# A change to a kernel

A Trainium2 kernel in raw Bass. Each change is traced through the code before it is run; then its result is given, and at the end why.

## The inputs

From the reference program:

~~~python
D_MODEL = 1024
BATCH = 1
SEQ = 512
DEPTH = 1
DEC_BATCH = 8
DEC_SEQ = 8
PAST_LEN = 4096
PAGE_SIZE = 128
POOL_WIDTH = D_MODEL // 2
POOL_WINDOWS = (2, 4, 8, 16)
N_POOL_GROUPS = len(POOL_WINDOWS)
POOL_GROUP = POOL_WIDTH // N_POOL_GROUPS
POOL_HIST = max(POOL_WINDOWS) - 1
N_HEADS = 8
HEAD_DIM = 64
ATTN_WIDTH = N_HEADS * HEAD_DIM
MOBA_BLOCK = 256
MOBA_TOPK = 3
Q_BLOCK = 128
ATTN_SCALE = HEAD_DIM ** -0.5
MIX_IN = POOL_WIDTH + 3 * ATTN_WIDTH
MIX_WIDTH = POOL_WIDTH + ATTN_WIDTH
N_GROUPS = 4
EXPERTS_PER_GROUP = 8
N_EXPERTS = N_GROUPS * EXPERTS_PER_GROUP
EXPERT_TOPK = 2
D_FF_EXPERT = D_MODEL // 2
ROW_BLOCK = 128
EPS = 1e-6
kernel_name = 'hymba_pool_moba_hmoe_step'
_drawn_inputs = setup_inputs
def setup_inputs(seed: int = 0) -> dict:
    key = jax.random.key(seed)
    ks = jax.random.split(key, 32)
    f32 = jnp.float32
    D = D_MODEL
    n_pages = PAST_LEN // PAGE_SIZE
    n_used = DEC_BATCH * n_pages
    n_phys = n_used + max(1, n_used // 4)
    def nrm(k, shape, scale):
        return jax.random.normal(k, shape, f32) * scale
    return {
        'x_prompt': nrm(ks[0], (BATCH, SEQ, D), 1.0),
        'x_sample': nrm(ks[1], (DEC_BATCH, DEC_SEQ, D), 1.0),
        'cache_k': nrm(ks[2], (DEPTH, n_phys, PAGE_SIZE, N_HEADS, HEAD_DIM), 1.0),
        'cache_v': nrm(ks[3], (DEPTH, n_phys, PAGE_SIZE, N_HEADS, HEAD_DIM), 1.0),
        'state_pool': nrm(ks[4], (DEPTH, DEC_BATCH, POOL_HIST, POOL_WIDTH), 1.0),
        'page_table': jax.random.permutation(ks[5], n_phys)[:n_used].reshape(DEC_BATCH, n_pages).astype(jnp.int32),
        'c_prompt': nrm(ks[6], (BATCH, D), 1.0),
        'c_sample': nrm(ks[7], (DEC_BATCH, D), 1.0),
        'w_ada': nrm(ks[8], (DEPTH, D, 6 * D), 0.5 * D ** -0.5),
        'b_ada': nrm(ks[9], (DEPTH, 6 * D), 0.01),
        'g_attn_norm': 1.0 + nrm(ks[10], (DEPTH, D), 0.02),
        'w_in': nrm(ks[11], (DEPTH, D, MIX_IN), D ** -0.5),
        'g_q': 1.0 + nrm(ks[12], (DEPTH, HEAD_DIM), 0.02),
        'g_k': 1.0 + nrm(ks[13], (DEPTH, HEAD_DIM), 0.02),
        'w_pool': nrm(ks[14], (DEPTH, N_POOL_GROUPS, POOL_GROUP, POOL_GROUP), POOL_GROUP ** -0.5),
        'pool_scale': 1.0 + nrm(ks[15], (DEPTH, POOL_WIDTH), 0.02),
        'w_out': nrm(ks[16], (DEPTH, MIX_WIDTH, D), MIX_WIDTH ** -0.5),
        'g_ffn_norm': 1.0 + nrm(ks[17], (DEPTH, D), 0.02),
        'w_group': nrm(ks[18], (DEPTH, D, N_GROUPS), D ** -0.5),
        'b_group': nrm(ks[19], (DEPTH, N_GROUPS), 0.01),
        'w_expert': nrm(ks[20], (DEPTH, D, N_EXPERTS), D ** -0.5),
        'b_expert': nrm(ks[21], (DEPTH, N_EXPERTS), 0.01),
        'w_gate': nrm(ks[22], (DEPTH, N_EXPERTS, D, D_FF_EXPERT), D ** -0.5),
        'w_up': nrm(ks[23], (DEPTH, N_EXPERTS, D, D_FF_EXPERT), D ** -0.5),
        'w_down': nrm(ks[24], (DEPTH, N_EXPERTS, D_FF_EXPERT, D), D_FF_EXPERT ** -0.5),
    }
def setup_inputs(seed=0):
    import zlib
    import numpy as np
    out = dict(_drawn_inputs(seed))
    spreads = {}
    factors = {'cache_v': 3.164,
     'b_ada': 3.716,
     'g_attn_norm': 2.992,
     'g_q': 8.0,
     'g_k': 2.809,
     'pool_scale': 8.0,
     'g_ffn_norm': 5.665,
     'b_group': 8.0,
     'b_expert': 31.433}
    for name, (base, spread) in spreads.items():
        noise = np.random.default_rng([zlib.crc32(name.encode()), seed]).standard_normal(out[name].shape)
        drawn = base * np.exp(spread * noise) if base else spread * noise
        out[name] = jnp.asarray(drawn.astype(out[name].dtype))
    for name, factor in factors.items():
        out[name] = (out[name] * factor).astype(out[name].dtype)
    return out
~~~

## The kernel

This version passes the check below. Parts that the changes do not touch are left out, as marked.

~~~python
import concourse.bass as bass
from concourse import mybir
from contextlib import ExitStack
import numpy as np
D = 1024
NP, NB, NQ = 512, 8, 8
NS = NB * NQ
NT = NP + NS
KT = D // 128
NSEQ = 1 + NB
PW, AW, HD, NH = 512, 512, 64, 8
HIST = 15
PAST, PAGE, BLK, TOPK = 4096, 128, 256, 3
# ... lines 14 to 25 left out
U = 4096
US = HIST + NQ
# ... lines 28 to 38 left out
def build_kernel(nc, d, o):
# ... lines 40 to 43 left out
    with ctx:
        def sb(name, shape, dt=f32):
            return ctx.enter_context(nc.sbuf_tensor(name, shape, dt))
        def sem(name):
            return ctx.enter_context(nc.semaphore(name))
        ring = sb("ring", [128, 6 * U])
        wbuf = sb("wbuf", [128, U])
        xP = wbuf[:, :].rearrange("p (k t) -> p k t", k=KT)
# ... lines 52 to 55 left out
        hP, hS = sb("hP", [128, KT, NP]), sb("hS", [128, KT, NS])
        mP, mS = hP, hS
        qP, kP = sb("qP", [128, 4, NP]), sb("kP", [128, 4, NP])
        vP = sb("vP", [128, NP // 128, AW])
        qS, kS = sb("qS", [128, 4, NS]), sb("kS", [128, 4, NS])
        vS = sb("vS", [128, AW])
        modT = sb("modT", [128, 6 * KT, NSEQ])
        big = sb("big", [128, PAST + 128 + 33 * 64])
        L = big[:, 0:PAST + 128]
# ... lines 65 to 70 left out
        cst = sb("cst", [128, CW])
        C = {n: cst[:, a:a + w] for n, (a, w) in CL.items()}
# ... lines 73 to 79 stand in the diff
        g1, g2 = gcols[:, 0:KT], gcols[:, KT:2 * KT]
        gq, gk = gcols[:, 2 * KT:2 * KT + 1], gcols[:, 2 * KT + 1:2 * KT + 2]
# ... lines 82 to 90 left out
        qst = part[:, 0:256].rearrange("p (s j c) -> p s j c", s=2, j=4)
        wrt = uxr[:, 1536:1536 + KT * 64].rearrange("p (k n) -> p k n", k=KT)
# ... lines 93 to 98 stand in the diff
        win1, win2 = (vP[:, :, :].rearrange("p a b -> p (a b)")[:, i * UW:(i + 1) * UW] for i in range(2))
# ... lines 100 to 108 left out
        B = [ctx.enter_context(nc.psum_tensor(f"bank{i}", [128, 512], f32)) for i in range(8)]
        h2d = nc.dram_tensor("h2d", (2 * NT, 512), f32, kind="Internal").ap()
        y2 = nc.dram_tensor("y2", (4 * NT, 512), f32, kind="Internal").ap()
        s = {n: sem(n) for n in (
            "small", "x_in", "filled", "wpool_in", "zeroed", "silu", "ada_part", "ada_copied", "ada_cols",
# ... lines 114 to 120 stand in the diff
            "routeS", "routeS_copied", "route_scoresS", "h_scaled2", "h2_ready", "h2_turn",
# ... lines 122 to 125 left out
        slot_full = [sem(f"slot_full{i}") for i in range(6)]
# ... lines 127 to 130 left out
        e_full = [[sem(f"e_full{p}{i}") for i in range(3)] for p in range(2)]
        slot = [ring[:, i * U:(i + 1) * U].rearrange("p (k n) -> p k n", k=KT) for i in range(6)]
        win_slot = (4, 5, 2, 3)
# ... lines 134 to 142 left out
        wo = [ring[:, i * U:(i + 1) * U].rearrange("p (k n) -> p k n", k=4) for i in (4, 3)]
        eslot = [[ring[:, i * U:(i + 1) * U] for i in three] for three in ((1, 2, 0), (5, 3, 4))]
        def chain(eng, sm, start=0):
            n = [0]
            def then(ins):
                n[0] += 1
                ins.then_inc(sm, 1)
                eng.wait_ge(sm, start + n[0])
# ... lines 151 to 222 left out
        def sp_pages(ap):
            return nc.values_load_multi_w_load_instructions(
# ... lines 225 to 235 stand in the diff
        def _(sp):
            sp.sem_inc(s["kv_used"], KVS)
            sp.dma_start(cT.rearrange("p (k s) -> p k s", s=NSEQ), d["cT"].rearrange("(k p) s -> p k s", p=128)).then_inc(s["small"], 16)
# ... lines 239 to 243 left out
            w_ada, w_in = d["w_ada"], d["w_in"]
# ... lines 245 to 263 left out
            def pair_loads(pr):
                for y in range(4 * NCH):
# ... lines 266 to 282 left out
                    if x == 21:
                        sp.wait_ge(s["tails_staged"], 5)
                        sp.dma_start(o["poolS"], tails).then_inc(s["stored"], 16)
# ... lines 286 to 304 stand in the diff
            wg, wu, wd = d["w_gate"], d["w_up"], d["w_down"]
            def load_expert(e, p, blk=None):
                for i, w in enumerate((wg, wu, wd)):
                    if blk is not None:
# ... lines 309 to 325 stand in the diff
            sp.wait_ge(s["count_ready"], 1)
# ... lines 327 to 475 left out
        pieces = [(qS[:, :, :].rearrange("p j t -> p (j t)"), 0), (kS[:, :, :].rearrange("p j t -> p (j t)"), 1)]
        pieces += [(qP[:, m, :], 0) for m in range(4)] + [(kP[:, m, :], 1) for m in range(4)]
# ... lines 478 to 498 stand in the diff
            act.wait_ge(s["zeroed"], 3)
            act.activation(scT[:, 0:KT * NSEQ], cT, ACT.Silu).then_inc(s["silu"], 1)
# ... lines 501 to 508 left out
            def head_square(i):
                x = pieces[i][0]
                act.activation(hsq[i][:, 0:x.shape[1]], x, ACT.Square).then_inc(s["hsq"], 1)
            def head_root(i):
                w = pieces[i][0].shape[1]
# ... lines 514 to 528 stand in the diff
                act.wait_ge(s["o_sum"], pr + 1)
# ... lines 530 to 564 left out
                act.activation(On, B[4][:, 0:256], ACT.Copy, scale=rinv).then_inc(s["o_scaled"], 1)
                act.wait_ge(s["oT"], pr + 1)
                act.sem_inc(s["settle"], 1)
                oT = B[2][:, 256:512].rearrange("p (s j c) -> p j s c", s=2, c=32)
                for h in range(2):
# ... lines 570 to 575 stand in the diff
                    for h in range(2):
                        act.activation(late_parts[h], B[7][:, 256 * h:256 * h + 256], ACT.Copy).then_inc(s["ada_copied"], 1)
# ... lines 578 to 588 stand in the diff
                        head_square(i)
                if x - 1 in ypool_at:
                    g = ypool_at[x - 1]
                    act.wait_ge(s["ypool"], g + 1)
                    act.activation(mP[:, g, :], B[5 + g % 2][:, :], ACT.Copy, scale=pscale[:, g:g + 1])
                    act.activation(mS[:, g, :], B[7 - 4 * (g % 2)][:, 0:NS], ACT.Copy, scale=pscale[:, g:g + 1])\
                        .then_inc(s["ypool_out"], 1)
                if x - 1 in z_at:
                    i, m = z_at[x - 1]
                    act.wait_ge(s["zP"], 4 * i + m + 1)
                    if (i, m) == (3, 0):
                        act.wait_ge(s["normed"], 6)
                    dst = (uX[:, m, HIST:HIST + NP], qP[:, m, :], kP[:, m, :], vP[:, m, :])[i]
# ... lines 602 to 609 stand in the diff
# ... lines 610 to 612 left out
# ... lines 613 to 620 stand in the diff
                        turned_out_p(x - 2)
                    if x % 2 == 0 and 0 <= x // 2 - 2 < 16:
                        e = x // 2 - 2
                        j, i = pairs[e]
                        act.wait_ge(s["p_valued"], e + 1)
                        act.activation(mP[:, 4 + j, 128 * i:128 * i + 128], B[3][:, 128:256], ACT.Copy).then_inc(s["p_stored"], 1)
                    if x % 2 == 0 and x // 2 < 16:
                        e = x // 2
                        w = 128 * (pairs[e][1] + 1)
                        for h in range(2):
                            z = 6 * (e % 2) + h
                            act.wait_ge(s["p_neg"], 2 * e + h + 1)
                            act.activation(plog[e % 2][h][:, 0:w], plog[e % 2][h][:, 0:w], ACT.Exp, bias=pst[:, z:z + 1],
                                           accum_out=pst[:, z + 2:z + 3]).then_inc(s["p_exp"], 1)
                if g in square2_at:
                    m = square2_at[g]
                    act.wait_ge(s["res1"], KT + m + 1)
                    if m >= 2:
                        act.wait_ge(s["sq_summed"], m - 1)
                    act.activation(sqt[m % 2], xP[:, m, :], ACT.Square).then_inc(s["squared2"], 1)
# ... lines 641 to 648 stand in the diff
            act.wait_ge(s["res1S"], 2)
            act.wait_ge(s["stored"], 5 * 16)
# ... lines 651 to 672 left out
# ... lines 673 to 678 stand in the diff
            act.activation(XT[0], B[0][:, :], ACT.Copy).then_inc(s["xT_ready"], 1)
# ... lines 680 to 695 left out
        def _(dve):
# ... lines 697 to 700 left out
            def ada_add(u, bank):
                dve.wait_ge(s["ada_cols"], u + 1)
                dve.tensor_tensor(modT[:, 4 * u:4 * u + 4, :], bank[:, 0:4 * NSEQ].rearrange("p (c s) -> p c s", s=NSEQ),
                                  bcol[:, 4 * u:4 * u + 4].unsqueeze(2).to_broadcast([128, 4, NSEQ]), ALU.add)\
                    .then_inc(s["ada_done"], 1)
            for u in range(4):
                ada_add(u, B[2 + u % 2])
            dve.wait_ge(s["ada_done"], 6)
# ... lines 709 to 734 stand in the diff
            nb = C["newbias"].rearrange("p (b t) -> p b t", b=NB // 2)
            def dve_pair(pr, point):
# ... lines 737 to 744 left out
                def new_keys():
                    dve.wait_ge(s["new_scored"], pr + 1)
                    dve.wait_ge(s["newT"], pr + 1)
                    dve.tensor_tensor_reduce(L[:, PAST:PAST + NS], B[3][:, 0:NS], nb[:, ds(pr, 1), :].rearrange("p a t -> p (a t)"),
                                             1.0, FLOOR, ALU.add, ALU.max, nmax).then_inc(s["new_out"], 1)
# ... lines 750 to 758 stand in the diff
# ... lines 759 to 805 left out
            def beside(x):
                if x in cols_at:
                    ada_add(4 + cols_at[x], B[7])
                if x in pool_at:
# ... lines 810 to 820 stand in the diff
                    for h in range(2):
                        lgt, z = plog[e % 2][h][:, 0:w], 6 * (e % 2) + h
                        if x % 2 == 0:
# ... lines 824 to 828 left out
                            dve.wait_ge(s["p_logits"], 2 * e + h + 1)
                            dve.tensor_reduce(pst[:, z:z + 1], lgt, AX.X, ALU.max, negate=True).then_inc(s["p_neg"], 1)
                        else:
                            dve.wait_ge(s["p_exp"], 2 * e + h + 1)
# ... lines 833 to 847 stand in the diff
                    dve.scalar_tensor_tensor(xP[:, m, :], B[5 + m % 2][:, :], modT[:, 2 * KT + m, 0:1], xP[:, m, :],
                                             ALU.mult, ALU.add).then_inc(s["res1"], 1)
                if g in sum2_at:
# ... lines 851 to 854 left out
                    else:
# ... lines 856 to 861 stand in the diff
# ... lines 862 to 864 left out
                if g in (124, 125):
# ... lines 866 to 868 left out
# ... lines 869 to 877 stand in the diff
# ... lines 878 to 1000 left out
            dve.tensor_tensor(blks[:, :, 2, :].rearrange("p (t k) b -> p t k b", k=2),
# ... lines 1002 to 1007 stand in the diff
# ... lines 1008 to 1028 left out
            def join_sample(f, bank, need):
# ... lines 1030 to 1032 left out
                then(dve.tensor_tensor(
                    add, bank.rearrange("p k (b q) -> p k b q", b=NB),
# ... lines 1035 to 1040 stand in the diff
                    dve.wait_ge(s["c_turned"], 2 * c + h + 1)
                    dve.scalar_tensor_tensor(xP[:, k, :], join_bank[c][h][:, :], modT[:, 5 * KT + k, 0:1], xP[:, k, :],
# ... lines 1043 to 1048 left out
            for t in range(TT):
                if t < TT - 1:
                    combine(t + 1)
                for f in range(2):
                    dve.wait_ge(s["c_turned"], NJ + 2 * t + f + 1)
                    bank = B[2 * (t % 2) + f]
# ... lines 1055 to 1063 left out
        def _(pe):
            pe.sem_inc(s["ada_done"], 2)
# ... lines 1066 to 1069 left out
            pe.sem_inc(s["newT"], 1)
            pe.sem_inc(s["o_sum"], 1)
            pe.sem_inc(s["o_scaled"], 1)
            pe.sem_inc(s["oT_out"], 1)
# ... lines 1074 to 1077 left out
            def ada_part(bank, w):
                for k in range(KT):
                    j = k % 4
                    last = pe.matmul(bank[32 * j:32 * j + 32, :], scT[:, NSEQ * k:NSEQ * k + 32], w[:, k, :], start=k < 4, stop=k >= 4)
                last.then_inc(s["ada_part"], 1)
# ... lines 1083 to 1095 left out
            def pool_tile(m, bank, k):
                return pe.matmul(bank[:, :], slot[4][:, k, 128 * m:128 * m + 128], hP[:, k, :], start=k == 0, stop=k == KT - 1)
            pe.wait_ge(s["h_scaled"], 1)
            pe.wait_ge(slot_full[4], 16)
            for k in range(KT):
# ... lines 1101 to 1122 stand in the diff
                if i in (5, 8, 9):
                    pe.wait_ge(s["hroot"], 8 if i > 5 else 4)
                if i in (4, 7):
# ... lines 1126 to 1143 stand in the diff
                            last = pe.matmul(B[3][32 * j:32 * j + 32, 0:NS], qst[:, i, j, :], kS[:, j, :], start=i == 0, stop=i == 1)
                    last.then_inc(s["new_scored"], 1)
# ... lines 1146 to 1151 stand in the diff
                    for i in range(2):
# ... lines 1153 to 1198 left out
                last.then_inc(s["o_sum"], 1)
                pe.wait_ge(s["o_scaled"], pr + 2)
                pe.transpose(B[2][:, 256:384], On[:, 0:128], C["ident"])
# ... lines 1202 to 1207 stand in the diff
                    for i in range(4):
                        last = pe.matmul(B[7][:, NSEQ * i:NSEQ * (i + 1)], late_parts[i // 2][:, 128 * (i % 2):128 * (i % 2) + 128],
                                         C["sel"], start=True, stop=True)
                    last.then_inc(s["ada_cols"], 1)
                if x in late_at:
# ... lines 1213 to 1215 left out
                    if j == 0:
                        pe.wait_ge(s["zP_out"], 1)
                    if j == 4:
                        pe.wait_ge(s["hroot"], 6)
                    if j == 6:
# ... lines 1221 to 1228 stand in the diff
                    g = ypool_at[x]
                    if g == 0:
# ... lines 1231 to 1237 stand in the diff
                    pe.matmul(B[7 - 4 * (g % 2)][:, 0:NS], wpool[:, g, :], uxs[:, g, :, HIST:US], start=True, stop=True)\
                        .then_inc(s["ypool"], 1)
                if x in z_at:
                    i, m = z_at[x]
                    if m == 0 and i:
                        pe.wait_ge(s["zP_out"], 4 * i)
# ... lines 1244 to 1248 left out
                    for k in range(KT):
# ... lines 1250 to 1252 left out
                        else:
# ... lines 1254 to 1262 stand in the diff
                pe.wait_ge(s["p_prob"], f + 1)
                if f:
                    pe.wait_ge(s["p_turned_out"], f)
                for t in range(i + 1):
# ... lines 1267 to 1274 stand in the diff
                        e = x // 2 - 2
                        j, i = pairs[e]
                        pe.wait_ge(s["p_turned_out"], 2 * e + 2)
                        pe.wait_ge(s["new_out"], g // 32 + 1)
# ... lines 1279 to 1286 left out
                    if x % 2 == 0 and x // 2 < 16:
                        e = x // 2
                        j, i = pairs[e]
# ... lines 1290 to 1314 stand in the diff
                    pe.wait_ge(s["res1"], KT + max(m - 1, 0))
# ... lines 1316 to 1325 left out
                if g == 123:
# ... lines 1327 to 1329 left out
                                      start=k == 0, stop=False)
# ... lines 1331 to 1338 stand in the diff
                    last = pe.matmul(B[7][64 * h:64 * h + 64, :], mS[:, k, :], wo[1][:, k - 4, 512 * h:512 * h + 512],
# ... lines 1340 to 1377 left out
            pe.wait_ge(s["hot"], 1)
# ... lines 1379 to 1384 stand in the diff
                        last = pe.matmul(bank[64 * h:64 * h + 64, 0:MAXBLK], rows[:, x, :], blks[:, x, c, :],
                                         start=x == 0, stop=x == 2 * TT - 1)
# ... lines 1387 to 1392 stand in the diff
            list_sum(B[3], 2).then_inc(s["weights_summed"], 1)
            def turn_rows(p):
                for c in range(4):
                    last = pe.transpose(B[0][:, 128 * c:128 * c + 128], Xg[p][:, 128 * c:128 * c + 128], C["ident"])
                last.then_inc(s["x_turned"], 1)
            pe.wait_ge(gathered[0], 16)
            turn_rows(0)
            def pe_expert(i, p):
                xv = XT[p].rearrange("q (c h r) -> q c h r", c=4, h=2)
                pe.wait_ge(s["xT_ready"], 2 * i + p + 1)
                for w in range(2):
                    pe.wait_ge(e_full[p][w], 16 * i + 16)
# ... lines 1405 to 1509 left out
    gq, gk = (_np.concatenate([a[n][0], a[n][0]])[:, None] for n in ("g_q", "g_k"))
# ... lines 1511 to 1519 left out
        "w_ada": units(a["w_ada"][0]), "w_in": units(a["w_in"][0]), "w_out": tiles(a["w_out"][0].reshape(2, 512, D)), "w_pool": a["w_pool"][0],
# ... lines 1521 to 1539 left out
~~~

## The check

Each version is built for the chip and then run in the instruction-level simulator with its race detector on. The run must end, and the outputs must be finite and agree with the reference within bounds. A version can fail by a data race, a semaphore race, a deadlock, NaN or inf, wrong values, a read of memory that it has not written, or a refusal by the build. The simulator fills memory that was never written with NaN and refuses most reads of bytes that still belong to an earlier tile.

## Change 1, to the kernel above

~~~diff
--- before.py
+++ after.py
@@ -73,7 +73,7 @@
         ones = sb("ones", [128, 128])
         cT = big[:, 6150:6150 + KT * NSEQ]
         tblS = sb("tblS", [128, 2, MAXBLK + 3], u32)
-        scT = tblS[:, :, :].rearrange("p h b -> p (h b)")[:, 0:96].bitcast(f32)
+        scT = sb("scT", [128, 96])
         part = sb("part", [128, 512])
         coef = part[:, 256:256 + KT * NSEQ].rearrange("p (k s) -> p k s", s=NSEQ)
         gcols = sb("gcols", [128, 2 * KT + 2 + 4 + 6 * KT])
@@ -93,6 +93,7 @@
         brt = uxr[:, 2048:2084]
         zr, halves = uxr[:, 2176:2176 + NT], uxr[:, 2176 + NT:2212 + NT]
         late_parts = [part[:, 256:512], mS[:, 0:4, :].rearrange("p k t -> p (k t)")]
+        last_parts = [hP[:, 5, 256 * h:256 * h + 256] for h in range(2)]
         wpool = hP[:, 4, :].rearrange("p (g n) -> p g n", g=4)
         hist = big[:, 5640:5640 + 4 * NB * HIST].rearrange("p (g b t) -> p g b t", g=4, b=NB)
         tails = vP[:, :, :].rearrange("p a b -> p (a b)")[:, 2 * UW:2 * UW + 4 * NSEQ * HIST]
@@ -114,7 +115,7 @@
             "ada_done", "squared", "sums", "rooted", "h_scaled", "h_ready", "zP", "zS", "zS_copied", "zS_turned", "zP_out", "zS_out",
             "placed", "tails_staged", "hsq", "hsum", "hroot", "normed", "pooled", "ypool", "ypool_out",
             "q_staged", "new_scored", "new_out", "kv_used", "s_out", "g_summed", "exp_bias", "probs", "turned", "turned_out",
-            "newT", "newT_out", "o_sum", "rinv_ready", "o_scaled", "oT", "oT_out", "x_back",
+            "newT", "newT_out", "o_sum", "rinv_ready", "o_scaled", "oT", "oT_out", "x_back", "xP_back",
             "p_scores", "p_logits", "p_neg", "p_exp", "p_prob", "p_turned", "p_turned_out", "p_out", "p_valued", "p_stored",
             "wo_full0", "wo_full1", "mixP", "mixS", "mixS_copied", "mixS_turned", "res1", "res1S", "squared2",
             "sq_summed", "sums2", "rooted2", "rms_spread", "rms_out", "sqS_done", "sumS_ready", "sumS_out", "rootS", "h2S_ready",
@@ -225,11 +226,11 @@
                 ap, engines=(mybir.EngineType.SP,), min_val=0, max_val=d["v"].shape[0] - 1,
                 skip_runtime_bounds_check_because="a page table names pages of the pool")[1]
         uxs = uX[:, :, HIST + NP:UW].rearrange("p g (b t) -> p g b t", b=NB)
-        late_load = (10, 19, 26, 28, 35, 37, 44, 55)
-        late_slot = (4, 4, 5, 4, 5, 4, 5, 5)
-        late_nth = (2, 3, 2, 4, 3, 5, 4, 5)
-        late_before = (0, 1, 0, 2, 3, 4, 5, 7)
-        late_at = {13: 0, 22: 1, 29: 2, 31: 3, 38: 4, 40: 5, 49: 6, 57: 7}
+        late_load = (10, 19, 24, 28, 37, 41)
+        late_slot = (4, 4, 5, 4, 5, 4)
+        late_nth = (2, 3, 2, 4, 3, 5)
+        late_before = (0, 1, 0, 2, 3, 4)
+        late_at = {14: 0, 23: 1, 28: 2, 32: 3, 41: 4, 45: 5}
         cols_at = {g + 1: j for g, j in late_at.items()}
         block = ctx.enter_context(nc.Block())
         @block.sync
@@ -286,19 +287,19 @@
                     if x == 66:
                         sp.wait_ge(s["normed"], 10)
                         sp.dma_start(ring[:, 4 * U:5 * U], d["w_out"][0]).then_inc(s["wo_full0"], 16)
-                    if x == 67:
-                        sp.dma_start(wbuf[:, :], d["xP"]).then_inc(s["x_back"], 16)
-                    if x == 69:
+                    if x == 68:
+                        sp.dma_start(wbuf[:, :], d["xP"]).then_inc(s["xP_back"], 16)
+                    if x == 74:
                         sp.wait_ge(s["ypool_out"], 4)
                         sp.dma_start(uxr[:, NT:NT + KT * NS], d["xS"]).then_inc(s["x_back"], 16)
                         sp.dma_start(uxr[:, 1536:1536 + KT * 64], d["w_route"]).then_inc(s["x_back"], 16)
                         sp.dma_start(brt, d["b_route"]).then_inc(s["x_back"], 16)
-                    if x == 72:
+                    if x == 84:
                         sp.dma_start(o["kT"].rearrange("(j p) t -> p j t", p=128)[:, :, 0:NP], kP[:, :, :]).then_inc(s["stored"], 16)
-                    if x == 75:
+                    if x == 88:
                         sp.wait_ge(s["zP_out"], 16)
                         sp.dma_start(o["v"][0:NP, :].rearrange("(r p) n -> p r n", p=128), vP[:, :, :]).then_inc(s["stored"], 16)
-                    if x == 80:
+                    if x == 96:
                         sp.dma_start(ring[:, 3 * U:4 * U], d["w_out"][1]).then_inc(s["wo_full1"], 16)
             for pr in range(NB // 2):
                 pair_loads(pr)
@@ -309,17 +310,21 @@
                         sp.wait_ge(s[("gate_done", "gate_up", "down")[i]], blk + 1)
                     sp.dma_start(eslot[p][i], w[ds(e, 1), :, :].rearrange("a q n -> (a q) n")).then_inc(e_full[p][i], 16)
             sp.wait_ge(s["p_stored"], 16)
-            sp.dma_start(eslot[1][0], wg[1]).then_inc(e_full[1][0], 16)
+            sp.dma_start(ring[:, 5 * U:6 * U], w_ada[10]).then_inc(slot_full[5], 16)
             for i, w in enumerate((wg, wu, wd)):
                 sp.wait_ge(s["kv_used"], 2 * NCH * NB + 2 * i + 2)
                 sp.dma_start(eslot[0][i], w[0]).then_inc(e_full[0][i], 16)
             sp.wait_ge(s["mixP"], 2 * KT)
             sp.wait_ge(s["mixS"], 1)
-            sp.dma_start(eslot[1][1], wu[1]).then_inc(e_full[1][1], 16)
+            sp.dma_start(ring[:, 3 * U:4 * U], w_ada[11]).then_inc(slot_full[3], 16)
             sp.dma_start(eslot[1][2], wd[1]).then_inc(e_full[1][2], 16)
             sp.wait_ge(s["zeroed"], 5)
             sp.dma_start(y2.rearrange("(p j) n -> p j n", p=128), zeros.unsqueeze(1).to_broadcast([128, 4 * NT // 128, 512]))\
                 .then_inc(s["filled"], 16)
+            sp.wait_ge(s["ada_part"], 11)
+            sp.dma_start(eslot[1][0], wg[1]).then_inc(e_full[1][0], 16)
+            sp.wait_ge(s["ada_part"], 12)
+            sp.dma_start(eslot[1][1], wu[1]).then_inc(e_full[1][1], 16)
             with sp.Fori(1, NE // 2 - 1) as i:
                 for p in range(2):
                     load_expert(2 * i + p, p, 2 * i + p - 2)
@@ -478,21 +483,31 @@
         hsq = [vP[:, 0, 0:256], vP[:, 1, 0:256]] + [vP[:, m, :] for m in range(4)]
         hsq += [ring[:, 4 * U + 512 * m:4 * U + 512 * (m + 1)] for m in range(4)]
         hrt = [vP[:, 2, 0:256], vP[:, 3, 0:256]] + hsq[2:]
-        square_at = {30: (2, 3), 34: (4, 5), 42: (6, 7), 44: (8, 9)}
-        sum_at = {32: (2, 3), 36: (4, 5), 46: (6, 7), 48: (8, 9)}
-        root_at = {33: (2, 3), 37: (4, 5), 47: (6, 7), 49: (8, 9)}
-        norm_at = {40: 2, 41: 3, 42: 4, 43: 5, 56: 6, 57: 7, 58: 8, 59: 9}
+        square_at = {28: (2, 3), 32: (4, 5), 46: (6, 7), 48: (8, 9)}
+        sum_at = {30: (2, 3), 34: (4, 5), 50: (6, 7), 52: (8, 9)}
+        root_at = {31: (2, 3), 35: (4, 5), 51: (6, 7), 53: (8, 9)}
+        norm_at = {38: 2, 39: 3, 40: 4, 41: 5, 55: 6, 56: 7, 57: 8, 58: 9}
         hbank = [B[3], B[2], B[5], B[3], B[7], B[3], B[5], B[7], B[5], B[3]]
         pool_at = {16: 0, 18: 1, 20: 2, 24: 3}
         pairs = [(j, i) for j in range(4) for i in range(4)]
         zbank = [B[6], B[5], B[6], B[5]]
-        z_at = {1: (0, 2), 4: (0, 3), 7: (1, 0), 11: (1, 1), 15: (1, 2), 20: (1, 3), 27: (2, 0), 34: (2, 1),
-                36: (2, 2), 39: (2, 3), 44: (3, 0), 50: (3, 1), 53: (3, 2), 55: (3, 3)}
-        ypool_at = {59: 0, 60: 1, 61: 2, 62: 3}
-        lower_at = {71: 0, 75: 1, 79: 2, 83: 3, 87: 4, 91: 5, 95: 6, 99: 7}
-        mix_at = {101: 0, 104: 1, 107: 2, 111: 3, 113: 4, 115: 5, 117: 6, 119: 7}
-        square2_at = {g + 1: m for g, m in mix_at.items()}
-        sum2_at = {103: 0, 106: 1, 109: 2, 113: 3, 115: 4, 117: 5, 119: 6, 120: 7}
+        z_at = {1: (0, 2), 3: (0, 3), 6: (1, 0), 11: (1, 1), 15: (1, 2), 17: (1, 3), 26: (2, 0), 35: (2, 1),
+                37: (2, 2), 39: (2, 3), 47: (3, 0), 55: (3, 1), 58: (3, 2), 59: (3, 3)}
+        ypool_at = {63: 0, 64: 1, 65: 2, 66: 3}
+        step_at = {g: x for x, g in enumerate((68, 69, 70, 71, 72, 73, 74, 75, 76, 77, 78, 80, 81, 82, 83, 84, 86, 87, 88, 89, 90,
+                                               91, 92, 93, 95, 96, 97, 99, 100, 101, 102, 103, 104, 105, 106))}
+        lower_at = {73: (0,), 75: (1,), 77: (2,), 79: (3, 4), 96: (5,), 99: (6,), 103: (7,)}
+        mix_at = {107: (0,), 109: (1,), 110: (2,), 111: (3, 4), 113: (5,), 116: (6,), 119: (7,)}
+        square2_at = {108: 0, 110: 1, 111: 2, 112: 3, 113: 4, 114: 5, 117: 6, 120: 7}
+        sum2_at = {110: 0, 112: 1, 113: 2, 114: 3, 115: 4, 116: 5, 118: 6, 120: 7}
+        def scored_by(g):
+            return 2 * sum(1 for h, x in step_at.items() if h <= g and x % 2 == 0 and x < 32)
+        def valued_by(g):
+            return sum(1 for h, x in step_at.items() if h <= g and x % 2 == 0 and x >= 4)
+        def lowered_by(g):
+            return sum(len(ms) for h, ms in lower_at.items() if h <= g)
+        def head_sums_by(g):
+            return 2 + 2 * sum(1 for h in sum_at if h <= g)
         @block.scalar
         def _(act):
             act.wait_ge(s["small"], 64)
@@ -514,15 +529,12 @@
                 act.wait_ge(s["hsum"], i + 1)
                 act.activation(hrt[i][:, 0:w], hbank[i][:, 0:w], ACT.Sqrt, scale=1.0 / HD, bias=C["eps"])\
                     .then_inc(s["hroot"], 1)
+            act.wait_ge(s["zS_out"], 1)
+            head_square(0)
+            head_root(0)
             act.wait_ge(s["zS_out"], 4)
+            head_square(1)
             act.wait_ge(s["placed"], 4)
-            head_square(0)
-            head_square(1)
-            head_root(0)
-            head_root(1)
-            act.wait_ge(s["normed"], 2)
-            act.dma_start(o["kT"].rearrange("(j p) t -> p j t", p=128)[:, :, NP:NT], kS[:, :, :]).then_inc(s["stored"], 16)
-            act.dma_start(o["v"][NP:NT, :], vS[0:NS, :]).then_inc(s["stored"], 16)
             act.wait_ge(s["zP"], 2)
             act.activation(uX[:, 1, HIST:HIST + NP], B[4][:, :], ACT.Copy).then_inc(s["zP_out"], 1)
             def act_pair(pr, point):
@@ -570,6 +582,12 @@
                     act.activation(mS[64 * h:64 * h + 64, 4:8, 2 * NQ * pr:2 * NQ * (pr + 1)].rearrange("p j (s q) -> p j s q", s=2),
                                    oT[64 * h:64 * h + 64, :, :, NQ * h:NQ * h + NQ], ACT.Copy).then_inc(s["oT_out"], 1)
             def projected_out(x):
+                if x == 0:
+                    head_root(1)
+                if x == 4:
+                    act.wait_ge(s["normed"], 2)
+                    act.dma_start(o["kT"].rearrange("(j p) t -> p j t", p=128)[:, :, NP:NT], kS[:, :, :]).then_inc(s["stored"], 16)
+                    act.dma_start(o["v"][NP:NT, :], vS[0:NS, :]).then_inc(s["stored"], 16)
                 if x in late_at:
                     j = late_at[x]
                     act.wait_ge(s["ada_part"], 5 + j)
@@ -578,11 +596,11 @@
                 for i in root_at.get(x, ()):
                     head_root(i)
                 if x in square_at:
-                    if x == 30:
+                    if 2 in square_at[x]:
                         act.wait_ge(s["pooled"], 4)
                         act.wait_ge(s["stored"], 3 * 16)
                         act.wait_ge(s["zP_out"], 8)
-                    if x == 42:
+                    if 6 in square_at[x]:
                         act.wait_ge(s["ada_part"], 4 + 6)
                         act.wait_ge(s["zP_out"], 12)
                     for i in square_at[x]:
@@ -602,8 +620,6 @@
                     act.activation(dst, zbank[m][:, :], ACT.Copy).then_inc(s["zP_out"], 1)
                     if (i, m) == (3, 3):
                         act.dma_start(wpool, d["w_pool"].rearrange("g p n -> p g n")).then_inc(s["wpool_in"], 16)
-            for pr in range(2):
-                act_pair(pr, projected_out)
             def turned_out_p(f):
                 e, h = divmod(f, 2)
                 i = pairs[e][1]
@@ -613,8 +629,8 @@
                 act.activation(pPT[e % 2][h][:, 0:i + 1, :], B[7][:, 0:128 * (i + 1)].rearrange("p (t q) -> p t q", q=128),
                                ACT.Copy).then_inc(s["p_turned_out"], 1)
             def prompt_out(g):
-                x = g - 64
-                if x <= 34:
+                if g in step_at:
+                    x = step_at[g]
                     if x % 2 == 0 and 0 <= x // 2 - 1 < 16:
                         turned_out_p(x - 2)
                     if x % 2 and 0 <= x // 2 - 1 < 16:
@@ -641,8 +657,11 @@
                 if g == 122:
                     act.wait_ge(s["sums2"], 1)
                     act.activation(rms2[:, :], B[2][:, 0:4], ACT.Sqrt, scale=1.0 / D, bias=C["eps"]).then_inc(s["rooted2"], 1)
-            for pr in range(2, 4):
-                act_pair(pr, prompt_out)
+            def beside(g):
+                projected_out(g)
+                prompt_out(g)
+            for pr in range(4):
+                act_pair(pr, beside)
             act.activation(rms2[:, 0:1], rms2[:, 1:2], ACT.Sqrt)
             act.wait_ge(s["mixS"], 1)
             act.activation(zoS, B[7][:, :], ACT.Copy).then_inc(s["mixS_copied"], 1)
@@ -673,6 +692,10 @@
             act.activation(gexp, gexp, ACT.Exp).then_inc(s["g_exp"], 1)
             act.wait_ge(s["g_exp_in"], 2)
             act.activation(eex, edif, ACT.Exp).then_inc(s["g_exp"], 1)
+            for j, halves_ in ((6, late_parts), (7, last_parts)):
+                act.wait_ge(s["ada_part"], 5 + j)
+                for h in range(2):
+                    act.activation(halves_[h], (B[6], B[2])[j - 6][:, 256 * h:256 * h + 256], ACT.Copy).then_inc(s["ada_copied"], 1)
             act.wait_ge(s["count_ready"], 1)
             n_pair = act.value_load(nint[0:1, 0:1], min_val=NE // 2, max_val=MAXBLK // 2)
             act.wait_ge(s["x_turned"], 1)
@@ -709,26 +732,26 @@
             norm_coef(dve, then, g1, 1)
             norm_scale(dve, then, s["h_scaled"], rstd[:, 0:NP], rstd[:, NP:NT], 0)
             dve.wait_ge(s["h_scaled"], 1 + KT)
-            for n_ in range(2):
+            then(dve.tensor_scalar(gq, gq, HD ** -0.5, None, ALU.mult))
+            then(dve.memset(qst, 0.0))
+            then(dve.memset(L[:, PAST:PAST + 128], 0.0))
+            def z_copied(n_):
                 dve.wait_ge(s["zS"], n_ + 1)
                 dve.tensor_copy(zst[n_], B[5 + n_][:, :]).then_inc(s["zS_copied"], 1)
-            dve.tensor_copy(vS[0:NS, :], B[6][0:NS, :]).then_inc(s["zS_out"], 1)
-            for n_, dst in enumerate((qS, kS)):
+            def z_turned(n_):
                 dve.wait_ge(s["zS_turned"], n_ + 1)
-                zt = B[n_][:, :].rearrange("p (c h t) -> p c h t", c=4, h=2)
-                if n_ == 0:
-                    dve.tensor_copy(uxs[:, :, :, HIST:US], zt[:, :, 0, :].rearrange("p c (b q) -> p c b q", b=NB))\
-                        .then_inc(s["zS_out"], 1)
-                dve.tensor_copy(dst[:, :, :], zt[:, :, 1, :]).then_inc(s["zS_out"], 1)
-            then(dve.tensor_scalar(gq, gq, HD ** -0.5, None, ALU.mult))
+                return B[n_][:, :].rearrange("p (c h t) -> p c h t", c=4, h=2)
+            z_copied(0)
+            zt = z_turned(0)
+            dve.tensor_copy(qS[:, :, :], zt[:, :, 1, :]).then_inc(s["zS_out"], 1)
+            dve.tensor_copy(uxs[:, :, :, HIST:US], zt[:, :, 0, :].rearrange("p c (b q) -> p c b q", b=NB)).then_inc(s["zS_out"], 1)
             def head_norm(i):
                 x, which = pieces[i]
                 r = hrt[i][:, 0:x.shape[1]]
                 dve.wait_ge(s["hroot"], i + 1)
                 then(dve.reciprocal(r, r))
                 dve.scalar_tensor_tensor(x, x, (gq, gk)[which], r, ALU.mult, ALU.mult).then_inc(s["normed"], 1)
-            then(dve.memset(qst, 0.0))
-            then(dve.memset(L[:, PAST:PAST + 128], 0.0))
+            dve.wait_ge(s["zS_out"], 1)
             head_norm(0)
             dve.wait_ge(s["normed"], 1)
             PER = 10
@@ -750,9 +773,14 @@
                 if pr:
                     new_keys()
                 else:
-                    head_norm(1)
+                    z_copied(1)
+                    dve.tensor_copy(vS[0:NS, :], B[6][0:NS, :]).then_inc(s["zS_out"], 1)
+                    dve.tensor_copy(kS[:, :, :], z_turned(1)[:, :, 1, :]).then_inc(s["zS_out"], 1)
                 dve.wait_ge(s["turned"], 8 * pr + 1)
                 for c in range(NCH):
+                    if c == 1 and pr == 0:
+                        dve.wait_ge(s["zS_out"], 4)
+                        head_norm(1)
                     if c == 2 and pr == 0:
                         new_keys()
                     point(32 * pr + 2 * c)
@@ -810,11 +838,11 @@
                     pooling(pool_at[x])
                 if x in norm_at:
                     head_norm(norm_at[x])
-            for pr in range(2):
-                dve_pair(pr, beside)
             def prompt_softmax(g):
-                x = g - 64
-                if x < 32:
+                if step_at.get(g, 32) < 32:
+                    x = step_at[g]
+                    if x == 0:
+                        dve.wait_ge(s["ada_done"], 2 + 4 + 6)
                     e = x // 2
                     j, i = pairs[e]
                     w = 128 * (i + 1)
@@ -833,15 +861,13 @@
                             dve.reciprocal(pst[:, z + 4:z + 5], pst[:, z + 2:z + 3]).then_inc(s["p_out"], 1)
                             dve.wait_ge(s["p_out"], 2 * e + h + 1)
                             dve.tensor_scalar(lgt, lgt, pst[:, z + 4:z + 5], None, ALU.mult).then_inc(s["p_prob"], 1)
-                if g in lower_at:
-                    m = lower_at[g]
+                for m in lower_at.get(g, ()):
                     if m == 0:
-                        dve.wait_ge(s["x_back"], 64)
+                        dve.wait_ge(s["xP_back"], 16)
                     dve.wait_ge(s["mixP"], m + 1)
-                    dve.scalar_tensor_tensor(xP[:, m, :], B[5][:, :], modT[:, 2 * KT + m, 0:1], xP[:, m, :],
+                    dve.scalar_tensor_tensor(xP[:, m, :], B[5 + m % 2][:, :], modT[:, 2 * KT + m, 0:1], xP[:, m, :],
                                              ALU.mult, ALU.add).then_inc(s["res1"], 1)
-                if g in mix_at:
-                    m = mix_at[g]
+                for m in mix_at.get(g, ()):
                     dve.wait_ge(s["mixP"], KT + m + 1)
                     if m == 0:
                         dve.wait_ge(s["res1"], KT)
@@ -856,6 +882,7 @@
                         dve.wait_ge(s["sq_summed"], m)
                         dve.tensor_tensor(sqa, sqa, sqt[m % 2], ALU.add).then_inc(s["sq_summed"], 1)
                 if g == 118:
+                    dve.wait_ge(s["x_back"], 48)
                     norm_coef(dve, then, g2, 4)
                 if g == 122:
                     dve.wait_ge(s["rooted2"], 1)
@@ -869,9 +896,11 @@
                     for k in range(4 * (g - 124), 4 * (g - 123)):
                         dve.scalar_tensor_tensor(hP[:, k, :], xP[:, k, :], coef[:, k, 0:1], B[5][:, :],
                                                  ALU.mult, ALU.mult).then_inc(s["h_scaled2"], 1)
-            dve.wait_ge(s["ada_done"], 14)
-            for pr in range(2, 4):
-                dve_pair(pr, prompt_softmax)
+            def both(g):
+                beside(g)
+                prompt_softmax(g)
+            for pr in range(4):
+                dve_pair(pr, both)
             then(dve.tensor_tensor(halves, C["ident"][:, 0:36], C["ident"][:, 64:100], ALU.add))
             dve.wait_ge(s["mixS_turned"], 1)
             zt = B[3][:, :].rearrange("p (c h b q) -> p c h b q", c=4, h=2, b=NB)
@@ -1002,6 +1031,8 @@
                               blks[:, :, 0, :].rearrange("p (t k) b -> p t k b", k=2),
                               wts[:, :, :].rearrange("p k t -> p t k").unsqueeze(3).to_broadcast([128, TT, 2, MAXBLK]),
                               ALU.mult).then_inc(s["weights_listed"], 1)
+            ada_add(4 + 6, B[6])
+            ada_add(4 + 7, B[2])
             dve.wait_ge(s["weights_summed"], 1)
             then(dve.tensor_copy(wtab, B[3][:, 0:MAXBLK]))
             n_last = dve.value_load(nint[0:1, 3 + NOV:4 + NOV], min_val=NE // 2 - 1, max_val=MAXBLK // 2 - 1)
@@ -1035,6 +1066,7 @@
                     modT[:, 5 * KT + 4 * f:5 * KT + 4 * f + 4, 1:NSEQ].unsqueeze(3).to_broadcast([128, 4, NB, NQ]), ALU.mult))
                 dve.tensor_tensor(xS[:, 4 * f:4 * f + 4, :], xS[:, 4 * f:4 * f + 4, :],
                                   part[:, 0:4 * NS].rearrange("p (k t) -> p k t", k=4), ALU.add).then_inc(s["final"], 1)
+            dve.wait_ge(s["ada_done"], 14)
             for c in range(4):
                 for h in range(2):
                     k = 4 * h + c
@@ -1101,22 +1133,24 @@
                 pe.wait_ge(s["h_ready"], k + 1)
                 last = pool_tile(0, B[7], k)
             last.then_inc(s["zP"], 1)
-            for n, units in enumerate(((0, 1), (3, 2))):
-                for i in units:
-                    pe.wait_ge(slot_full[win_slot[i]], 16 if i < 2 else 32)
-                for k in range(KT):
-                    for h, i in enumerate(units):
+            def sample_z(n, ks):
+                for k in ks:
+                    for h, i in enumerate(((0, 1), (3, 2))[n]):
                         last = pe.matmul(B[5 + n][64 * h:64 * h + 64, :], hS[:, k, :], slot[win_slot[i]][:, k, :],
                                          start=k == 0, stop=k == KT - 1)
-                last.then_inc(s["zS"], 1)
-            for n in range(2):
+                return last
+            def turn_z(n):
                 pe.wait_ge(s["zS_copied"], n + 1)
                 for c in range(4):
                     last = pe.transpose(B[n][:, 128 * c:128 * c + 128], zst[n][:, 128 * c:128 * c + 128], C["ident"])
                 last.then_inc(s["zS_turned"], 1)
-            for k in range(2):
-                pool_tile(1, B[4], k)
-            pe.wait_ge(s["zS_out"], 4)
+            pe.wait_ge(slot_full[5], 16)
+            sample_z(0, range(KT)).then_inc(s["zS"], 1)
+            pe.wait_ge(slot_full[2], 32)
+            pe.wait_ge(slot_full[3], 32)
+            sample_z(1, range(3))
+            turn_z(0)
+            sample_z(1, range(3, 7))
             def head_sum(i):
                 w = pieces[i][0].shape[1]
                 pe.wait_ge(s["hsq"], i + 1)
@@ -1126,18 +1160,19 @@
                     pe.wait_ge(s["ada_done"], 2 + 4 + (4 if i == 4 else 6))
                 pe.matmul(hbank[i][:, 0:w], C["heads"], hsq[i][:, 0:w], start=True, stop=True).then_inc(s["hsum"], 1)
             head_sum(0)
-            for k in range(2, 4):
+            sample_z(1, (7,)).then_inc(s["zS"], 1)
+            for k in range(4):
                 pool_tile(1, B[4], k)
-            head_sum(1)
+            turn_z(1)
             for k in range(4, KT):
                 last = pool_tile(1, B[4], k)
             last.then_inc(s["zP"], 1)
             def pe_pair(pr, point):
                 pe.wait_ge(s["q_staged"], pr + 1)
-                if pr == 2:
-                    pe.wait_ge(s["hroot"], 10)
-                if pr == 3:
-                    pe.wait_ge(s["p_stored"], 14)
+                if pr:
+                    pe.wait_ge(s["hroot"], head_sums_by(32 * pr - 1))
+                if valued_by(32 * pr - 1):
+                    pe.wait_ge(s["p_stored"], valued_by(32 * pr - 1))
                 def new_scores():
                     for j in range(4):
                         for i in range(2):
@@ -1146,6 +1181,8 @@
                 if pr:
                     new_scores()
                 for c in range(NCH):
+                    if c == 1 and pr == 0:
+                        pe.wait_ge(s["zS_out"], 4)
                     if c == 2 and pr == 0:
                         pe.wait_ge(s["normed"], 2)
                         new_scores()
@@ -1202,6 +1239,8 @@
                 pe.transpose(B[2][:, 368:496], On[:, 128:256], C["ident"]).then_inc(s["oT"], 1)
             pe.wait_ge(s["h_ready"], KT)
             def project(x):
+                if x == 0:
+                    head_sum(1)
                 if x in cols_at:
                     j = cols_at[x]
                     pe.wait_ge(s["ada_copied"], 4 + 2 * j + 2)
@@ -1221,8 +1260,8 @@
                         pe.wait_ge(s["hroot"], 8)
                     ada_part(B[7], slot[late_slot[j]])
                 if x in sum_at:
-                    pe.wait_ge(s["zP_out"], 8 if x < 46 else 12)
-                    pe.wait_ge(s["new_out"], 2)
+                    pe.wait_ge(s["zP_out"], 8 if sum_at[x][0] < 6 else 12)
+                    pe.wait_ge(s["new_out"], x // 32 + 1)
                     for i in sum_at[x]:
                         head_sum(i)
                 if x in ypool_at:
@@ -1231,9 +1270,12 @@
                         pe.wait_ge(s["pooled"], 4)
                         pe.wait_ge(s["zP_out"], 16)
                         pe.wait_ge(s["wpool_in"], 16)
-                        pe.wait_ge(s["ada_done"], 2 + 4 + 8)
+                        pe.wait_ge(s["ada_done"], 2 + 4 + 6)
+                        pe.wait_ge(s["hroot"], 10)
                     if g >= 2:
                         pe.wait_ge(s["ypool_out"], g - 1)
+                    if g % 2:
+                        pe.wait_ge(s["new_out"], x // 32 + 1)
                     pe.matmul(B[5 + g % 2][:, :], wpool[:, g, :], uX[:, g, HIST:HIST + NP], start=True, stop=True)
                     pe.matmul(B[7 - 4 * (g % 2)][:, 0:NS], wpool[:, g, :], uxs[:, g, :, HIST:US], start=True, stop=True)\
                         .then_inc(s["ypool"], 1)
@@ -1254,9 +1296,6 @@
                             last = pe.matmul(zbank[m][:, :], hP[:, k, 128 * m:128 * m + 128], zw[:, k, :],
                                              start=k == 0, stop=k == KT - 1)
                     last.then_inc(s["zP"], 1)
-            for pr in range(2):
-                pe_pair(pr, project)
-            pe.wait_ge(s["ypool_out"], 4)
             def turn_p(f):
                 e, h = divmod(f, 2)
                 i = pairs[e][1]
@@ -1267,8 +1306,8 @@
                     last = pe.transpose(B[7][:, 128 * t:128 * t + 128], plog[e % 2][h][:, 128 * t:128 * t + 128], C["ident"])
                 last.then_inc(s["p_turned"], 1)
             def prompt_part(g):
-                x = g - 64
-                if x <= 34:
+                if g in step_at:
+                    x = step_at[g]
                     if 0 <= x // 2 - 1 < 16:
                         turn_p(x - 2)
                     if x % 2 == 0 and 0 <= x // 2 - 2 < 16:
@@ -1290,25 +1329,24 @@
                         if e == 0:
                             pe.wait_ge(s["normed"], 10)
                             pe.wait_ge(s["zP_out"], 16)
+                            pe.wait_ge(s["ypool_out"], 4)
                         else:
                             pe.wait_ge(s["p_logits"], 2 * e)
-                        if g - 1 in lower_at:
-                            pe.wait_ge(s["res1"], lower_at[g - 1] + 1)
+                        if lowered_by(g - 1):
+                            pe.wait_ge(s["res1"], lowered_by(g - 1))
                         for h in range(2):
                             pe.matmul(B[5 + h][:, 0:128 * (i + 1)], qP[64 * h:64 * h + 64, j, 128 * i:128 * i + 128],
                                       kP[64 * h:64 * h + 64, j, 0:128 * (i + 1)], start=True, stop=True).then_inc(s["p_scores"], 1)
-                if g in lower_at:
-                    m = lower_at[g]
+                for m in lower_at.get(g, ()):
                     if m == 0:
                         pe.wait_ge(s["wo_full0"], 16)
-                    pe.wait_ge(s["p_logits"], min(2 * (x // 2) + 2, 32))
-                    if x > 31:
-                        pe.wait_ge(s["res1"], m)
+                    pe.wait_ge(s["p_logits"], scored_by(g))
+                    if m > 1:
+                        pe.wait_ge(s["res1"], m - 1)
                     for k in range(4):
-                        last = pe.matmul(B[5][:, :], wo[0][:, k, 128 * m:128 * m + 128], mP[:, k, :], start=k == 0, stop=k == 3)
+                        last = pe.matmul(B[5 + m % 2][:, :], wo[0][:, k, 128 * m:128 * m + 128], mP[:, k, :], start=k == 0, stop=k == 3)
                     last.then_inc(s["mixP"], 1)
-                if g in mix_at:
-                    m = mix_at[g]
+                for m in mix_at.get(g, ()):
                     if m == 0:
                         pe.wait_ge(s["p_stored"], 16)
                         pe.wait_ge(s["wo_full1"], 16)
@@ -1331,8 +1369,11 @@
                     pe.wait_ge(s["rms_spread"], 1)
                     pe.wait_ge(s["res1"], 2 * KT)
                     pe.matmul(B[5][:, :], ones[:, :], spread, start=True, stop=True).then_inc(s["rms_out"], 1)
-            for pr in range(2, 4):
-                pe_pair(pr, prompt_part)
+            def pe_beside(g):
+                project(g)
+                prompt_part(g)
+            for pr in range(4):
+                pe_pair(pr, pe_beside)
             pe.wait_ge(s["oT_out"], 9)
             for k in range(4, KT):
                 for h in range(2):
@@ -1379,6 +1420,17 @@
             pe.matmul(B[7][:, 0:32 * TT], ones[:, :], cnt[:, 0:TT, :].rearrange("p t e -> p (t e)"), start=True, stop=False)
             pe.matmul(B[7][:, 0:32 * TT], C["before"], hotm.rearrange("p t e -> p (t e)"), start=False, stop=True)
             pe.matmul(B[7][:, 32 * TT:32 * TT + 32], ones[:, :], cnt[:, TT, :], start=True, stop=True).then_inc(s["ranked"], 1)
+            def last_columns(j, bank, halves_):
+                pe.wait_ge(s["ada_copied"], 4 + 2 * j + 2)
+                for i in range(4):
+                    last = pe.matmul(bank[:, NSEQ * i:NSEQ * (i + 1)], halves_[i // 2][:, 128 * (i % 2):128 * (i % 2) + 128],
+                                     C["sel"], start=True, stop=True)
+                last.then_inc(s["ada_cols"], 1)
+            pe.wait_ge(slot_full[5], 16 * 4)
+            ada_part(B[6], slot[5])
+            pe.wait_ge(slot_full[3], 16 * 3)
+            ada_part(B[2], slot[3])
+            last_columns(6, B[6], late_parts)
             def list_sum(bank, c):
                 for x in range(2 * TT):
                     for h in range(2):
@@ -1387,6 +1439,7 @@
                 return last
             pe.wait_ge(s["listed"], 1)
             list_sum(B[5], 1).then_inc(s["lists_summed"], 1)
+            last_columns(7, B[2], last_parts)
             pe.wait_ge(s["count_ready"], 1)
             n_last = pe.value_load(nint[0:1, 3 + NOV:4 + NOV], min_val=NE // 2 - 1, max_val=MAXBLK // 2 - 1)
             pe.wait_ge(s["weights_listed"], 1)
@@ -1395,6 +1448,7 @@
                 for c in range(4):
                     last = pe.transpose(B[0][:, 128 * c:128 * c + 128], Xg[p][:, 128 * c:128 * c + 128], C["ident"])
                 last.then_inc(s["x_turned"], 1)
+            pe.wait_ge(s["ada_done"], 14)
             pe.wait_ge(gathered[0], 16)
             turn_rows(0)
             def pe_expert(i, p):
~~~

### Trace

1. The hunks in order.
- `scT` leaves `tblS` for its own [128, 96] tile. `last_parts` is added in `hP[:, 5]`, and semaphore `xP_back` is added.
- Late ada loads drop from 8 to 6, with new points in `late_load` and `late_at`.
- SP moves xP to 68 on `xP_back`, the `x_back` loads to 74, the stores to 84 and 88, and `w_out[1]` to 96. Its tail loads `w_ada[10]` into slot 5 and `w_ada[11]` into slot 3.
- New tables: head squares/sums/roots/norms, `z_at`, `ypool_at`, `step_at`, `lower_at`, `mix_at`, `square2_at`, `sum2_at`.
- ACT: head 0 goes early, `head_root(1)` moves to point 0, the sample stores to point 4, and copies for units 10 and 11 are added.
- DVE: `z_copied` and `z_turned` are split around the first pair, and `ada_add` for units 10 and 11 is added. Lowering alternates B[5]/B[6].
- PE: sample z is interleaved, `head_sum(1)` goes to point 0, project and prompt work are merged, and `ada_part` is added on B[6] and B[2].

2. `scT`: does `ada_part` read unwritten bytes? At k=7 it reads columns 63 to 94, and Silu writes 0 to 71. ACT first waits `zeroed` 3, so a fill under that name is expected; the line is left out. Growth is 384 bytes, and the SBUF total cannot be formed from printed declarations.

3. Sample z: `zS_out` now counts qS=1, uxs=2, vS=3, kS=4. Previously uxs was also the second. `head_square(0)` waits 1 and reads qS; DVE waits 1 before `head_norm(0)`. Both match.

4. Does B[6] get overwritten at point 1 by z (0,2), before the `c == 1` wait? DVE still reads B[6] for zst and vS. PE at `project(0)` runs `head_sum(1)`, which waits `hsq` 2. ACT gives that only after `zS_out` 4. Point 1 is therefore ordered behind both reads.

5. Is there a cycle at the start? DVE: `head_norm(0)` needs `hroot` 1, which needs `hsum` 1; PE issues that sum after `turn_z(0)`. DVE then enters pair 0, copies zst[1], and PE's `turn_z(1)` proceeds. `hroot` 2 comes from ACT point 0, and DVE asks for it only at c=1. ACT's `normed` 2 at point 4 follows. No cycle appears.
The interrupted group in B[6] keeps its bits: the transposes go to B[0] and the head sum to B[3], and the two halves use separate quadrants.

6. `hrt[1]` is vP columns 1536 to 1791, and `tails` starts at 2·711=1422 and ends at 1962. Root 1 now comes after ACT's second `zP_out`, where before it came ahead. Could tails be staged too early? The staging engine and its wait are left out. This stays open.

7. Late units. Slot 4: j=0, 1, 3, 5 with nth 2, 3, 4, 5. Slot 5: j=2, 4 with nth 2, 3. j=5 is loaded at 41 after unit count 4 (j=3 at 32). z (0,3) at 3 and load 10, and z (1,3) at 17 and load 24, each have gap 7, one wider than before.
`ada_part` reaches 4+6=10 at point 45, and ACT's square at 46 waits 10 before overwriting slot 4. `head_sum(4)` at 34 needs `ada_done` 10, given by columns at 33; `head_sum(7)` at 50 needs 12, given at 46.

8. Banks of the head sums. `head_sum(5)` at 34 waits `hroot` 4 (roots at 31). j=4 at 41 writes B[7] after `hroot` 6 (roots at 35). ypool 0 at 63 waits `hroot` 10 (roots at 53) and `wpool_in`; z (3,3) at 59 is copied at 60. ypool 1 and 3 share B[3] with new scores, and each waits `new_out` 3 at points 64 and 66.

9. Prompt steps. `step_at` has 35 entries, x=0 at 68 and x=34 at 106. e=0 waits `ypool_out` 4, produced at ACT point 67. Pair 3 waits `p_stored` `valued_by(95)`: x=4..24 even gives 11, and ACT stores the 11th at 95. B[3] is then free for new scores.

10. Lowering. Point 73 (x=5) waits `p_logits` 6, given at 72. At 79, m=3 takes B[6] after `res1` 2, and m=4 takes B[5] after `res1` 3, from 77. Last: 103 is x=31, waiting 32 logits. The next score waits `lowered_by(g - 1)`. Both banks are covered.

11. Mix. Point 107 needs `p_stored` 16, given at 106. m=4 at 111 waits `res1` 11, from 110. Square m=4 at 113 waits `sq_summed` 3, given by sum m=2 at DVE 113, which needs of ACT only `squared2` from 111. Square m=7 at 120 waits 6, given at 116; sum m=7 at 120 follows. No circle.

12. `x_back` now ends at 48, and DVE waits 48 at 118. xP is waited for separately at m=0. A left-out wait for 64 would hang, but none is printed. Norm coefficients use modT units 8 and 9, inside `ada_done` 12; gates 10 and 11 are first used in the join. The `late_parts` storage is safe at ypool, since PE waits `ada_done` 12.
Is wbuf free at load 68? That load runs a few points ahead, while z ends at 59; the ring wait is left out.

13. Tail. Slot 5 fills are 16·4: first window, j=2, j=4, unit 10. Slot 3 is 16·3. `w_ada[10]` follows `p_stored` 16; `w_ada[11]` follows all `mixP` and `mixS`. The expert loads wait `ada_part` 11 and 12.
ACT copies after 11 and 12, so `ada_copied` reaches 18 and 20, exactly what `last_columns` asks. DVE adds units 10 and 11 at `ada_cols` 11 and 12, giving `ada_done` 14. PE issues `last_columns(7)` before waiting `weights_listed`, and DVE has issued the listing first, so neither holds the other. PE's wait for 14 comes ahead of `turn_rows`, protecting B[2].

14. The stores still reach `stored` 5·16: poolS, two sample stores at point 4, kT at 84, v at 88. `zP_out` 16 is waited at 88, ahead of the slot 3 reload at 96.

15. All printed counts agree. The riskiest new access is z (0,2) writing B[6] at point 1, closed by `hsq` 2 behind `zS_out` 4. The open points are the tails overlap, scratch hidden in left-out lines, and SBUF room. The forecast is a pass.

Verdict before the run: it passes the check (chance of passing: 73 in 100).

### Result

The version passed the check. It also gave the right result on a Trainium2 chip.

## Why change 1 passed

A near version failed with a data race:

~~~text
PsumBankConflict: PSUM bank conflict (core 0): DVE READ(bank3) and the earlier PE WRITE(bank3) both use PSUM bank 3, partitions 0-31, and nothing orders them: the earlier instruction is PE instruction #1074 and engine DVE is only synchronized with PE instructions through #1068.
Prior Instruction I-7579 :  PE Matmult out=[dt.float32@bank3_set:[[512, 128], [1, 64]]] in=[dt.float32@uxr_set+1253:[[2844, 128], [23, 8], [1, 8]], dt.float32@hP_set+2176:[[4096, 128], [1, 128]]] start_tensor_calc=True stop_tensor_calc=True tile_size=(128, 128) tile_position=(0, 0)  update:S[ypool]++1
[cut]
~~~

From that version to this one:

~~~diff
--- before.py
+++ after.py
@@ -1275,4 +1275,6 @@
                     if g >= 2:
                         pe.wait_ge(s["ypool_out"], g - 1)
+                    if g % 2:
+                        pe.wait_ge(s["new_out"], x // 32 + 1)
                     pe.matmul(B[5 + g % 2][:, :], wpool[:, g, :], uX[:, g, HIST:HIST + NP], start=True, stop=True)
                     pe.matmul(B[7 - 4 * (g % 2)][:, 0:NS], wpool[:, g, :], uxs[:, g, :, HIST:US], start=True, stop=True)\
@@ -1447,4 +1449,5 @@
                     last = pe.transpose(B[0][:, 128 * c:128 * c + 128], Xg[p][:, 128 * c:128 * c + 128], C["ident"])
                 last.then_inc(s["x_turned"], 1)
+            pe.wait_ge(s["ada_done"], 14)
             pe.wait_ge(gathered[0], 16)
             turn_rows(0)
~~~

The easiest place to break was bank 3 at point 64. For pair 2 PE runs `new_scores()` into `B[3][32 * j:32 * j + 32, 0:NS]`, and DVE's `new_keys()` reads `B[3][:, 0:NS]`. The change moves `ypool_at` to `{63: 0, 64: 1, 65: 2, 66: 3}`, so groups 1 and 3 write the same columns through `B[7 - 4 * (g % 2)]` just after those scores. The wait `pe.wait_ge(s["new_out"], x // 32 + 1)` asks 3 at points 64 and 66, and DVE's third increment comes with pair 2's read.

The near version lacks it. It also lacks `pe.wait_ge(s["ada_done"], 14)` before `turn_rows(0)`, but that line stands after all four pairs and orders nothing at point 64. Its message names I-7579 with `update:S[ypool]++1`; `uxr_set+1253` is 711+527+15 and `hP_set+2176` is 2048+128, both group 1, so point 64. DVE is synchronized only through #1068 and the matmul is #1074. The reader is likely `new_keys()` of pair 2. Before the change groups 1 and 3 ran at 60 and 62, behind the `pe.wait_ge(s["new_out"], 2)` in `sum_at`.

The rule, from the PSUM page: two engines on one bank and quadrant at once collide, reads included. On a chip this means error 1004 or wrong data (near version not run there).

The trace in hindsight. The forecast was right. Step 8 decided it: groups 1 and 3 share B[3] with the new scores and wait `new_out` 3 at points 64 and 66, the very line missing from the near version. Step 15 ranks z (0,2) on B[6] as riskiest; its closure, `hsq` 2 behind `zS_out` 4, recounts correctly, though the near version's run broke on bank 3. Step 2 (who fills the rest of `scT`, and SBUF room), step 6 (tails staging against `hrt[1]`) and step 12 (reuse of wbuf at load 68, any `x_back` wait) rested on left-out lines. The simulator pass settles them for the checker, and the chip run gave the right result.

To carry over. When a schedule change moves matmuls past a pair boundary into a PSUM bank that another engine still reads, recompute the count that marks that pair's read as done and check that PE waits for it before the write.
